# Output projection of the mixer regrouped to three, two and three row tiles, with new PSUM banks, engine split and step schedule around it

A Trainium2 kernel in raw Bass, reviewed for correctness before it was run.

## The reference

~~~python
import math
import jax, jax.numpy as jnp
from jax import lax
import numpy as np
D_MODEL = 1024
BATCH = 1
SEQ = 1024
DEPTH = 1
HEAD_DIM = 64
POOL_WINDOWS = (2, 4, 8, 16)
POOL_GROUP_DIM = D_MODEL // 16
POOL_DIM = len(POOL_WINDOWS) * POOL_GROUP_DIM
ATTN_GROUPS = ((128, 1), (512, 4), (2048, 16))
N_ATTN_HEADS = (D_MODEL - POOL_DIM) // HEAD_DIM
HEADS_PER_GROUP = N_ATTN_HEADS // len(ATTN_GROUPS)
ATTN_DIM = N_ATTN_HEADS * HEAD_DIM
D_MIX = POOL_DIM + ATTN_DIM
D_IN = POOL_DIM + 3 * ATTN_DIM
D_FF = 64 * int(math.ceil(8 * D_MODEL / (3 * 64)))
RMS_EPS = 1e-6
kernel_name = "hymba_pool_dilated_alibi_macaron"
def alibi_slopes():
    s = np.array([2.0 ** (-8.0 * (i + 1) / N_ATTN_HEADS) for i in range(N_ATTN_HEADS)], np.float32)
    return jnp.asarray(s)
def rmsnorm(x, g):
    xf = x.astype(jnp.float32)
    y = xf * lax.rsqrt(jnp.mean(xf * xf, axis=-1, keepdims=True) + RMS_EPS)
    return (y * g.astype(jnp.float32)).astype(x.dtype)
def swiglu(h, w_gate, w_up, w_down):
    return (jax.nn.silu(h @ w_gate) * (h @ w_up)) @ w_down
def pool_mixer(u, w_lin, scale):
    B, S, _ = u.shape
    G = len(POOL_WINDOWS)
    uf = u.astype(jnp.float32).reshape(B, S, G, POOL_GROUP_DIM)
    csum = jnp.concatenate([jnp.zeros((B, 1, G, POOL_GROUP_DIM), jnp.float32),
                            jnp.cumsum(uf, axis=1)], axis=1)
    t = jnp.arange(S)
    outs = []
    for g, w in enumerate(POOL_WINDOWS):
        lo = jnp.clip(t - w // 2, 0, S)
        hi = jnp.clip(t - w // 2 + w, 0, S)
        cg = csum[:, :, g]
        win_sum = jnp.take(cg, hi, axis=1) - jnp.take(cg, lo, axis=1)
        mean = win_sum / (hi - lo).astype(jnp.float32)[None, :, None]
        outs.append(mean - uf[:, :, g])
    y = jnp.stack(outs, axis=2).astype(u.dtype)
    y = jnp.einsum('bsgc,gce->bsge', y, w_lin)
    return y.reshape(B, S, POOL_DIM) * scale
def dilated_window_attention(q, k, v, window, dilation, slopes):
    B, S, H, Dh = q.shape
    n_side = (window // 2) // dilation
    blk = n_side
    L = S // dilation
    nb = -(-L // blk)
    Lp = nb * blk
    def to_sub(a):
        return a.reshape(B, L, dilation, H, Dh).transpose(0, 2, 1, 3, 4).reshape(B * dilation, L, H, Dh)
    def windows(a):
        a = jnp.pad(to_sub(a), ((0, 0), (blk, Lp - L + blk), (0, 0), (0, 0)))
        a = a.reshape(-1, nb + 2, blk, H, Dh)
        return jnp.concatenate([a[:, :-2], a[:, 1:-1], a[:, 2:]], axis=2)
    qs = jnp.pad(to_sub(q), ((0, 0), (0, Lp - L), (0, 0), (0, 0))).reshape(-1, nb, blk, H, Dh)
    kw, vw = windows(k), windows(v)
    rel = jnp.arange(3 * blk)[None, :] - blk - jnp.arange(blk)[:, None]
    key_idx = (jnp.arange(nb)[:, None] - 1) * blk + jnp.arange(3 * blk)[None, :]
    valid = (jnp.abs(rel) <= n_side)[None] & ((key_idx >= 0) & (key_idx < L))[:, None, :]
    dist = (jnp.abs(rel) * dilation).astype(jnp.float32)
    bias = -slopes.astype(jnp.float32)[:, None, None] * dist[None]
    s = jnp.einsum('znqhd,znkhd->znhqk', qs, kw).astype(jnp.float32) * (Dh ** -0.5)
    s = jnp.where(valid[None, :, None], s + bias[None, None], -jnp.inf)
    m = jnp.max(s, axis=-1, keepdims=True)
    p = jnp.exp(s - m)
    den = jnp.sum(p, axis=-1)
    o = jnp.einsum('znhqk,znkhd->znqhd', p, vw.astype(jnp.float32))
    den_t = jnp.swapaxes(den, 2, 3)
    o = o / den_t[..., None]
    lse = jnp.swapaxes(m[..., 0], 2, 3) + jnp.log(den_t)
    def from_sub(a):
        a = a.reshape((B, dilation, Lp) + a.shape[3:])[:, :, :L]
        a = jnp.swapaxes(a, 1, 2)
        return a.reshape((B, S) + a.shape[3:])
    return from_sub(o), from_sub(lse)
def attention_mixer(q, k, v):
    B, S = q.shape[:2]
    slopes = alibi_slopes()
    outs, lses = [], []
    for gi, (window, dilation) in enumerate(ATTN_GROUPS):
        hs = slice(gi * HEADS_PER_GROUP, (gi + 1) * HEADS_PER_GROUP)
        o, lse = dilated_window_attention(q[:, :, hs], k[:, :, hs], v[:, :, hs],
                                          window, dilation, slopes[hs])
        outs.append(o)
        lses.append(lse)
    alpha = jax.nn.softmax(jnp.stack(lses, axis=0), axis=0)
    o = jnp.concatenate([outs[g] * alpha[g][..., None] for g in range(len(ATTN_GROUPS))], axis=2)
    return o.reshape(B, S, ATTN_DIM).astype(q.dtype)
def setup_inputs(seed: int = 0) -> dict:
    key = jax.random.key(seed)
    ks = jax.random.split(key, 20)
    f32 = jnp.float32
    def nrm(k, shape, fan_in):
        return jax.random.normal(k, shape, f32) * (fan_in ** -0.5)
    def gain(k, n):
        return 1.0 + 0.02 * jax.random.normal(k, (DEPTH, n), f32)
    return {
        "x": jax.random.normal(ks[0], (BATCH, SEQ, D_MODEL), f32),
        "g_ffn1_pre": gain(ks[1], D_MODEL),
        "w1_gate": nrm(ks[2], (DEPTH, D_MODEL, D_FF), D_MODEL),
        "w1_up": nrm(ks[3], (DEPTH, D_MODEL, D_FF), D_MODEL),
        "w1_down": nrm(ks[4], (DEPTH, D_FF, D_MODEL), D_FF),
        "g_ffn1_post": gain(ks[5], D_MODEL),
        "g_mix_pre": gain(ks[6], D_MODEL),
        "w_in": nrm(ks[7], (DEPTH, D_MODEL, D_IN), D_MODEL),
        "w_pool_lin": nrm(ks[8], (DEPTH, len(POOL_WINDOWS), POOL_GROUP_DIM, POOL_GROUP_DIM), POOL_GROUP_DIM),
        "pool_scale": gain(ks[9], POOL_DIM),
        "w_out": nrm(ks[10], (DEPTH, D_MIX, D_MODEL), D_MIX),
        "g_mix_post": gain(ks[11], D_MODEL),
        "g_ffn2_pre": gain(ks[12], D_MODEL),
        "w2_gate": nrm(ks[13], (DEPTH, D_MODEL, D_FF), D_MODEL),
        "w2_up": nrm(ks[14], (DEPTH, D_MODEL, D_FF), D_MODEL),
        "w2_down": nrm(ks[15], (DEPTH, D_FF, D_MODEL), D_FF),
        "g_ffn2_post": gain(ks[16], D_MODEL),
    }
def reference(x, g_ffn1_pre, w1_gate, w1_up, w1_down, g_ffn1_post, g_mix_pre, w_in,
              w_pool_lin, pool_scale, w_out, g_mix_post, g_ffn2_pre, w2_gate, w2_up,
              w2_down, g_ffn2_post):
    B, S, _ = x.shape
    for l in range(DEPTH):
        x = x + 0.5 * rmsnorm(swiglu(rmsnorm(x, g_ffn1_pre[l]), w1_gate[l], w1_up[l], w1_down[l]),
                              g_ffn1_post[l])
        h = rmsnorm(x, g_mix_pre[l])
        z = h @ w_in[l]
        u = z[..., :POOL_DIM]
        qkv = z[..., POOL_DIM:].reshape(B, S, 3, N_ATTN_HEADS, HEAD_DIM)
        a_pool = pool_mixer(u, w_pool_lin[l], pool_scale[l])
        a_attn = attention_mixer(qkv[:, :, 0], qkv[:, :, 1], qkv[:, :, 2])
        mix = jnp.concatenate([a_pool.astype(x.dtype), a_attn.astype(x.dtype)], axis=-1) @ w_out[l]
        x = x + rmsnorm(mix, g_mix_post[l])
        x = x + 0.5 * rmsnorm(swiglu(rmsnorm(x, g_ffn2_pre[l]), w2_gate[l], w2_up[l], w2_down[l]),
                              g_ffn2_post[l])
    return x
_drawn_inputs = setup_inputs
def setup_inputs(seed=0):
    import zlib
    import numpy as np
    out = dict(_drawn_inputs(seed))
    spreads = {}
    factors = {'g_ffn1_pre': 3.802,
     'g_ffn1_post': 5.631,
     'g_mix_pre': 3.698,
     'pool_scale': 12.003,
     'g_mix_post': 11.96,
     'g_ffn2_pre': 20.5,
     'g_ffn2_post': 36.563}
    for name, (base, spread) in spreads.items():
        noise = np.random.default_rng([zlib.crc32(name.encode()), seed]).standard_normal(out[name].shape)
        drawn = base * np.exp(spread * noise) if base else spread * noise
        out[name] = __import__('jax').numpy.asarray(drawn.astype(out[name].dtype))
    for name, factor in factors.items():
        out[name] = (out[name] * factor).astype(out[name].dtype)
    return out
~~~

## The kernel before

This version passed the check below.

Parts that the change does not touch are left out, as marked.

~~~python
from contextlib import ExitStack
import numpy as np
import concourse.bass as bass
from concourse import mybir
F32 = mybir.dt.float32
F32R = mybir.dt.float32r
ALU = mybir.AluOpType
ACT = mybir.ActivationFunctionType
AX = mybir.AxisListType
P = 128
SEQ, D = 1024, 1024
HALF = SEQ // 2
HT = HALF // P
NT = SEQ // P
DT = D // P
FF = 64 * -(-8 * D // (3 * 64))
HEAD = 64
NGROUP, HPG = 3, 4
POOL_DIM = D // 4
POOL_WINDOWS = (2, 4, 8, 16)
DILATION = (1, 4, 16)
N_HEADS = NGROUP * HPG
SIDE = 64
RMS_EPS = 1e-6
QK_SCALE = HEAD ** -0.5
MASKED = 1e30
NTILES = NGROUP * NT
PAD = max(POOL_WINDOWS) // 2
SLOPES = [float(np.float32(2.0 ** (-8.0 * (i + 1) / N_HEADS))) for i in range(N_HEADS)]
STAT_EXP = 7
POOL_STEPS = 1 + 2 * (2 + 4) + 4 * len(POOL_WINDOWS)
GP, PAIRS, PROD, HALF_D = 10, 11, 7, DT // 2
UNITS = 2 * GP
TAIL0 = 2 * P * GP
TAIL = FF - TAIL0 - P
X_T, Y_T, Z_T = range(3)
FIRST_G = [(X_T, 0), (Y_T, 0), (Z_T, 0)], [(Z_T, 1), (X_T, 1), (Y_T, 1)]
FIRST_M = [(0, 0), (1, 0), (0, 4), (1, 4), (0, 3), (1, 3), (0, 2), (1, 2), (0, 1), (1, 1), (0, 5), (1, 5), (0, 6), (1, 6)]
M_ORDER = FIRST_M + [(n, k) for n in range(2, UNITS) for k in range(PROD)]
M_STEPS = len(M_ORDER)
G_STEPS, D_STEPS = M_STEPS + 6, PAIRS * PROD
M_FRONT = 4
M_AT = {nk: m + 3 if m < M_FRONT else m + 6 for m, nk in enumerate(M_ORDER)}
TAIL_AT = {(X_T, 0): 0, (Y_T, 0): 1, (Z_T, 0): 2, (Z_T, 1): 7, (X_T, 1): 8, (Y_T, 1): 9}
TAIL_BANK = {(X_T, 0): 7, (Y_T, 0): 6, (Z_T, 0): 7, (Z_T, 1): 1, (X_T, 1): 5, (Y_T, 1): 1}
FIRST_STEPS = M_AT[2, 0]
G_BANK = (0, 1, 2, 3, 0, 1, 3)
OP_A11, OP_A12, OP_S2, OP_S3, OP_S1, OP_A22, OP_S4 = range(7)
OP_A21 = OP_S2
X_OP = (OP_A11, OP_S2, OP_S3, OP_S1, OP_A12, OP_A22, OP_S4)
T_AT = {1: 1, 2: 2, 3: 0, 5: 3}
T_USER = (3, 1, 2, 5)
T_LIST = [(0, 0), (0, 1), (1, 0), (0, 2), (1, 2), (0, 3), (1, 1), (1, 3)]\
    + [(n, t) for n in range(2, UNITS) for t in (0, 2, 1, 3)]
T_NO = {nt: i + 1 for i, nt in enumerate(T_LIST)}
POST_LIST = [(0, 1), (0, 2), (0, 3), (1, 1), (1, 2), (1, 3), (0, 4), (1, 4), (0, 5), (1, 5)]\
    + [(n, e) for n in range(2, UNITS) for e in range(1, 6)]
POST_NO = {ne: i + 1 for i, ne in enumerate(POST_LIST)}
POSTS = len(POST_LIST)
TURN2_AFTER = {0: 0, 1: 1, 3: 2, 4: 3}
TURN1_BANK, TURN2_BANK = (6, 0, 2, 4), (2, 0, 2, 6)
S_LIST = [(o, i) for o in (OP_S3, OP_S1, OP_S2, OP_S4) for i in range(HT)]
S_NO = {x: i + 1 for i, x in enumerate(S_LIST)}
N_S = len(S_LIST)
B11, B12, B21, B22 = range(4)
T_DOWN = [(B22,), (B21, "+", B22), (B21, "-", B11), (B12, "-", B22), (B21,), (B11,), (B12,)]
D_BANK = (4, 0, 0, 4, 0, 4, 0)
ON_TOP = (2, 6)
HALF_ROWS = (0, 1, 2)
FIRST_J = (1,) + (0,) * (PROD - 1)
SUM_AT = [sum(1 for t in T_DOWN[:q] if len(t) == 3) for q in range(PROD + 1)]
D_SUMS = SUM_AT[-1] * PAIRS
AHEAD = {4: 0, 6: 1}
U_SUMS = [(0, "+", 1), (2, "+", 1), (2, "-", 0), (0, "+", 3), (3, "-", 1)]
H_OF = (7, 8, 1, 0, 4, 5, 6)
C11, C12, C21, C22 = range(4)
ACT_EVAC = [((C11, -1.0), (C12, 1.0)), ((C21, -1.0),), (), ((C22, 1.0),), (), (), ()]
DVE_EVAC = [(), (), ((C11, "+"), (C21, "+")), ((C12, "+"),), ((C11, "+"),), ((C21, "+"), (C22, "-")), ((C22, "+"),)]
W_GROUPS = [(0, 1), (1, 3), (3, 5), (5, 8), (8, 11)]
SQ1_AT, Z_AT, NEW_AT, SQ2_AT, NORM_AT = (0, 1, 2, 3), (2, 4, 6, 9), (3, 5, 7, 10), (4, 6, 8, 11), (6, 8, 10, 13)
TURN_AT, TURN_BANK, LO_AT, EVAC_AT = (14, 15, 17, 18), (4, 6, 4, 6), (15, 16, 18, 19), (11, 12, 12, 13)
RING, ST = 6, 6
LAST_PARTS = [(slice(0, D),)] * (HT - 1) + [(slice(0, HALF), slice(HALF, D))]
RAW_SLOTS = 4
IN_UNITS = (POOL_DIM + 3 * N_HEADS * HEAD) // P
OUT_UNITS = DT
OUT_TILES = [(0, 1), (2, 3, 4), (5, 6, 7)]
def down_step(d):
    q, j = divmod(d, PAIRS)
    return q, (j + FIRST_J[q]) % PAIRS
_sizes = [G_STEPS, D_STEPS, IN_UNITS, IN_UNITS, 3 * OUT_UNITS, G_STEPS, D_STEPS]
_starts = [sum(_sizes[:n]) for n in range(len(_sizes) + 1)]
G0, D0 = [_starts[0], _starts[5]], [_starts[1], _starts[6]]
IN_U0, OUT_U0, STEPS_ALL = [_starts[2], _starts[3]], _starts[4], _starts[-1]
D_SLOT = (1, 2, 0)
LATE = 5
LATE0 = D_STEPS - LATE
LATE_AHEAD = {LATE0 - 3: (LATE0 - 1, LATE0), LATE0 - 2: (LATE0 + 1, LATE0 + 2), LATE0 - 1: (LATE0 + 3,), LATE0: (LATE0 + 4,)}
_groups = [2 + 6 * a + 2 * g + e for g in range(NGROUP) for a in range(3) for e in range(2)]
IN_COLS = [_groups + [0, 1], [0, 1] + _groups]
Q_FFN, Q_MIX = (0, 16), 8
R_FFN, R_MIX = (0, 16), 8
OUT_SQ1, OUT_NEW, OUT_SQ2 = (7, 8, 16, 17, 19), (8, 9, 17, 18, 21), (9, 10, 18, 19, 22)
OUT_NORM, OUT_TURN = (10, 11, 19, 20), (12, 14, 20, 22)
EARLY = len(OUT_SQ1)
FILL, FILL_BANK = (6, 0, 8, 3, 14), (5, 5, 5, 5, 6)
STEPS = NTILES + 3
SCHEDULE = {
    (6, "mid"): [("step", 0)],
    (7, "mid"): [("step", 1)], (8, "mid"): [("step", 2)],
    (8, "end"): [("v", b) for b in range(0, 4)],
    (9, "mid"): [("between", 0)],
    (9, "end"): [("step", 3)],
# ... lines 114 to 117 left out
    (14, "mid"): [("v", 4)], (14, "end"): [("v", 5)],
    (15, "mid"): [("v", 6)], (15, "end"): [("v", 7)],
    (16, "mid"): [("step", 11)], (16, "end"): [("step", 12)],
    (17, "mid"): [("step", 13)], (17, "end"): [("step", 14)],
    (18, "mid"): [("step", 15)], (18, "end"): [("step", 16)],
    (19, "mid"): [("wh", 0), ("wl", 0), ("stat", 8), ("step", 17)], (19, "end"): [("stat", 9), ("step", 18)],
}
AFTER_IN = [("nat", 0), ("v", 8), ("wh", 1), ("step", 19), ("wl", 1), ("v", 9), ("pool", 0), ("step", 20), ("v", 10), ("pool", 1),
            ("step", 21), ("xh", 0), ("v", 11), ("pool", 2), ("step", 22), ("xl", 0), ("pool", 3), ("stat", 19),
            ("step", 23), ("unit", 0), ("stat", 20), ("xh", 1), ("step", 24), ("nat", 1), ("step", 25), ("step", 26)]
SCORES_FIRST = 19
LAST_VALUES = 2
HI_AT, LO_AT_ROW = 0, 32
OUT_EARLY = OUT_UNITS - 1
POOL_LO = (5, 6, 7)
V_NO, POOL_NO = (*range(8), 11, 12, 14, 16), (13, 15, 17, 18)
STAT_NO = {8: (1, 0), 9: (1, 1), 19: (2, 0), 20: (2, 1)}
TR_NAT, TR_ROWS, TR_END = (10, 21), 22, 36
SPREAD_IN = {l: (20 + 2 * l, 21 + 2 * l) for l in range(2, OUT_UNITS)}
TR_BANK = [4 + b for b in range(4)] + [7] * 7 + [5, 7] * 5 + [5] + [7, 4, 5, 6] * 3 + [7, 4]
TR_ON_DVE = (1, 3, 4, 5, 7, 10, 11, 16, 21, *range(22, TR_END))
TR_ON_ACT = [b not in TR_ON_DVE for b in range(TR_END)]
def s_banks(n):
    return 0 if n >= 19 and n % 2 else 2
def natural(ap, g, c):
    if g == 0:
        return ap[:, c * HALF:(c + 1) * HALF]
    d = DILATION[g]
    n = d // 2
# ... lines 147 to 157 left out
def layer_program(nc, io, out, xs1, xs2):
    hd = nc.dram_tensor("hd_dram", (PROD, PAIRS, P, HALF), F32).ap()
    ctx = ExitStack()
    with ctx:
        def sb(name, shape, dt=F32):
            return ctx.enter_context(nc.sbuf_tensor(name, shape, dt))
        def over(kb, name, shape, dt=F32):
            with ExitStack() as st:
                if kb:
                    st.enter_context(nc.sbuf_tensor("in_front_of_" + name, [P, 256 * kb], F32))
                return st.enter_context(nc.sbuf_tensor(name, shape, dt))
        def sem(name):
            return ctx.enter_context(nc.semaphore(name))
# ... lines 171 to 187 left out
        with ExitStack() as st:
            st.enter_context(nc.sbuf_tensor("in_front_of_wins", [P, 4 * D], F32))
            wins = [st.enter_context(nc.sbuf_tensor(f"win{n}", [P, PAD + SEQ], F32)) for n in (0, 1)]
# ... lines 191 to 226 left out
        with ExitStack() as st:
            st.enter_context(nc.sbuf_tensor("in_front_of_probsT", [P, 136 * 256 + 2 * (PAD + SEQ)], F32))
            probsT = st.enter_context(nc.sbuf_tensor("probsT", [P, 2, 2, HPG * P], F32))
# ... lines 230 to 237 left out
        ps = ctx.enter_context(nc.psum_tensor("ps", [P, 8, 512], F32))
# ... lines 239 to 308 left out
        pT_done = sem("pT_done")
        pT_act = sem("pT_act")
        pT_dve = sem("pT_dve")
        pv_done = sem("pv_done")
        o_done = sem("o_done")
        between_in = sem("between_in")
        stat_step = sem("stat_step")
        stat_exp = sem("stat_exp")
        coef_done = sem("coef_done")
        pool_lo = sem("pool_lo")
        rows_hi = sem("rows_hi")
        spread_in = sem("spread_in")
        w_hi_done = sem("w_hi_done")
        pool_step = sem("pool_step")
        zeroed = sem("zeroed")
        def wait(eng, s, n):
            if n > 0:
                eng.wait_ge(s, n)
        def unit_slot(n):
# ... lines 328 to 333 left out
        def t_tile(n, t):
            return t_sum[:, t, :].rearrange("p (a f) -> p a f", a=HALF_D)
        def small(slot, part):
            at = slot % 2 * HALF
            return ring[:, slot // 2, part, at:at + HALF].rearrange("p (a f) -> p a f", a=HALF_D)
        def big(slot, part):
            return ring[:, slot, part, :]
        def d_ops(p, d):
# ... lines 342 to 345 left out
        def d_ahead(p, d):
            if p and d >= LATE0 - 3:
                return LATE_AHEAD.get(d, ())
            return (d + 2,) if d + 2 < D_STEPS else ()
        def out_slot(u):
            return (u - IN_U0[0]) % 2 if u < OUT_U0 else (u - OUT_U0) % 3
        def g_bank(n, k):
# ... lines 353 to 403 left out
        def s_sum(o, i):
            y = y1 if o in (OP_S2, OP_S3) else y0
            at = slice(0, HALF) if o in (OP_S1, OP_S2) else slice(HALF, D)
            return y[:, i, at]
        def x_split(q, part):
            i = q % NT
            cols = bass.ds(i % HT * P, P)
# ... lines 411 to 416 left out
        def x_stored(eng, r):
            eng.wait_ge(x_out[r % 2], 16 * (r // 2 + 1))
        def tr_copied(eng, b):
            on_act = TR_ON_ACT[b]
            eng.wait_ge(tr_act if on_act else tr_dve, sum(1 for a in TR_ON_ACT[:b + 1] if a == on_act))
# ... lines 422 to 446 left out
        def _(sp):
            def load_tail(p, t):
                if p:
                    sp.wait_ge(lo_done, G0[1] + t - RAW_SLOTS + 1)
                dst = raw[:, t, :].rearrange("p (a f) -> p a f", a=DT)
                for c, name in enumerate((("gate",), ("up",), ("gate", "up"))[t]):
# ... lines 453 to 465 left out
            def store_tail(p):
                for x in sorted(H_OF):
                    if x < 4:
                        tail_ready(sp, p, x)
                    else:
                        sp.wait_ge(u_done, 5 * PAIRS * p + x - 3)
                    sp.dma_start(hd[H_OF.index(x), 0, :, :], tail_operand(x)).then_inc(h_out, 16)
            def store_h(p, j):
                sp.wait_ge(h_out, 16 * PROD * (PAIRS * p + j + 1))
                for x in sorted(H_OF):
                    if x < 4:
                        sp.wait_ge(h_done, 4 * (GP * p + j) + x + 1)
                    else:
                        sp.wait_ge(u_done, 5 * (PAIRS * p + j + 1) + x - 3)
                    sp.dma_start(hd[H_OF.index(x), j + 1, :, :], h_operand(x)).then_inc(h_out, 16)
            def gate_up(p):
                load_unit(p, 0)
# ... lines 483 to 504 left out
            def load_down(p, b, g):
                j0, j1 = W_GROUPS[g]
                w, cols = io[f"w{p + 1}_down"], slice(b % 2 * HALF, (b % 2 + 1) * HALF)
                if j0 == 0:
                    rows = (P, TAIL)[b // 2]
                    r0 = TAIL0 + b // 2 * P
                    sp.dma_start(wd_block(b, 0)[0:rows, :], w[r0:r0 + rows, cols]).then_inc(wd_in[b][g], 16)
                    if rows == TAIL:
                        sp.dma_start(wd_block(b, 0)[TAIL:P, :], w[r0:r0 + rows, cols]).then_inc(wd_in[b][g], 16)
                    return
                dst = wd12[j0 // 5][:, j0 % 5:j0 % 5 + j1 - j0, :] if b == B12 else wd[b][:, j0:j1, :]
# ... lines 516 to 540 left out
            def load_proj(u, dst, src):
                k = u - IN_U0[0]
                sp.wait_ge(lo_done, D0[0] if k < RAW_SLOTS else u - RAW_SLOTS + 1)
                sp.dma_start(dst(raw[:, k % RAW_SLOTS, :]), src).then_inc(p_loaded[k % RAW_SLOTS], 16)
            def project():
                for hf in (0, 1):
# ... lines 547 to 574 left out
        def _(act):
            def hi_tail(p, t):
                if p:
                    act.wait_ge(tr_done, TR_END)
                act.wait_ge(tail_in[t], (16, 16, 32)[t] * (p + 1))
                act.activation(tail_w[t][:, 0, :], raw[:, t, :], ACT.Copy).then_inc(hi_done, 1)
            def hi_g(p, m):
                n, k = M_ORDER[m]
# ... lines 583 to 593 left out
            def hi_d(p, d):
# ... lines 595 to 611 left out
                a.then_inc(hi_done, 1)
            def hi_proj(u):
                k = u - IN_U0[0]
                act.wait_ge(p_loaded[k % RAW_SLOTS], 16 * (k // RAW_SLOTS + 1))
                if u < OUT_U0 + 2:
                    act.wait_ge(used, D0[0] + D_STEPS - 2 + k if k < 2 else u - 1)
# ... lines 618 to 622 left out
                act.activation(big(out_slot(u), 0), raw[:, k % RAW_SLOTS, :], ACT.Copy)\
                   .then_inc(hi_done if u < OUT_U0 else w_hi_done, 1)
            squares = [0, 0]
            def x_load(r):
# ... lines 627 to 631 left out
                if r in (R_MIX, R_MIX + 1):
                    act.wait_ge(pT_done, NTILES)
                if r in (R_FFN[1], R_FFN[1] + 1):
                    act.wait_ge(lo_done, D0[1])
# ... lines 636 to 668 left out
            def x_hi(q, bank):
# ... lines 670 to 674 left out
                a.then_inc(xhi_done, 1)
            def x_copy(q, bank, late=False):
                if late:
                    act.wait_ge(xlo_done, q + 1)
# ... lines 679 to 909 left out
                    elif what == "stat" and TR_ON_ACT[n]:
                        copy_stat(tr_copy, n)
            def joint_softmax():
                act.wait_ge(stat_step, STAT_EXP)
                e = nat[:, 0, :, :].rearrange("p g n -> p (g n)")
                act.activation(e, e, ACT.Exp).then_inc(stat_exp, 1)
                for n in range(NTILES - LAST_VALUES, NTILES):
                    act.wait_ge(pv_done, n + 1)
                    act.activation(o_tile(n), o_values(), ACT.Copy).then_inc(o_done, 1)
                for c in (0, 1):
                    act.wait_ge(tr_done, TR_ROWS + c + 1)
                    act.activation(coef_rows[:, c * HALF:(c + 1) * HALF], ps[:, TR_BANK[TR_ROWS + c], :], ACT.Copy)\
                       .then_inc(rows_hi, 1)
                hi_proj(OUT_U0 + 2)
                out_x_hi(2)
                hi_proj(OUT_U0 + 3)
                for l in range(3, OUT_UNITS - 1):
                    hi_proj(OUT_U0 + l + 1)
                    out_x_hi(l)
            def out_x_hi(n):
                tiles = OUT_TILES[n // OUT_UNITS]
                if n < OUT_UNITS:
                    for b in POOL_NO[2 * n:2 * n + 2] if n < 2 else SPREAD_IN[n]:
                        tr_copied(act, b)
                act.wait_ge(used, OUT_U0 + n - 2)
                x = mixT[:, n % OUT_UNITS, tiles[0] * P:(tiles[-1] + 1) * P]
                act.activation(hs_out[0][:, n % 3, 0:x.shape[-1]], x, ACT.Copy).then_inc(hi_done, 1)
            def out_hi(n):
                hi_proj(OUT_U0 + n)
                out_x_hi(n)
            def evac_mix(part):
                for b, i in enumerate(OUT_TILES[part]):
                    if b < len(OUT_TILES[part]) - 1:
                        act.wait_ge(mix_fin, sum(len(t) - 1 for t in OUT_TILES[:part]) + b + 1)
                    else:
                        act.wait_ge(used, OUT_U0 + OUT_UNITS * (part + 1))
                    act.activation(y_tile(i)[:, 0:HALF], ps[:, 2 * b, :], ACT.Copy).then_inc(mix_act, 1)
            def project_out():
# ... lines 948 to 1016 left out
        def _(dve):
# ... lines 1018 to 1056 left out
            def x_norm(q, g_pre):
# ... lines 1058 to 1062 left out
                dve.scalar_tensor_tensor(out=dst, in0=y_tile(i), scalar=r2[:, i:i + 1], in1=g_pre[:, :], op0=ALU.mult,
                                         op1=ALU.mult).then_inc(xn_done, 1)
            def x_lo(q, bank, copied=False):
                dve.wait_ge(xhi_done, q + 1)
                if copied:
# ... lines 1068 to 1072 left out
            def split_first(p, i):
# ... lines 1074 to 1077 left out
                if p and i >= 2:
                    x_stored(dve, R_MIX + HT + i)
                dve.tensor_tensor(s_sum(OP_S3, i), y0[:, i, 0:HALF], ps[:, bank, :], ALU.subtract).then_inc(s3_done, 1)
            def split_rest(p, i):
                q, bank = Q_FFN[p] + HT + i, TURN2_BANK[i]
                x_second_lo(q, bank, 1)
                dve.wait_ge(s3_done, HT * p + i + 1)
                dve.tensor_tensor(s_sum(OP_S2, i), ps[:, bank + 1, :], s_sum(OP_S3, i), ALU.subtract).then_inc(xlo_done, 1)
            def x_second_lo(q, bank, b):
                dve.tensor_tensor(x_split(q, 1)[b], x_turned(bank, b), x_split(q, 0)[b].bitcast(F32), ALU.subtract)
# ... lines 1088 to 1090 left out
            def s_14(p, i):
                dve.wait_ge(xlo_done, Q_FFN[p] + HT + i + 1)
                dve.tensor_tensor(s_sum(OP_S1, i), s_sum(OP_S2, i), s_sum(OP_S1, i), ALU.add).then_inc(s14_done, 1)
                dve.tensor_tensor(s_sum(OP_S4, i), s_sum(OP_S4, i), s_sum(OP_S2, i), ALU.subtract).then_inc(s14_done, 1)
            def s_lo(p, o):
                for i in range(HT):
                    dve.wait_ge(shi_done, N_S * p + S_NO[o, i])
                    cols = slice(i * P, (i + 1) * P)
                    dve.tensor_tensor(xg[:, o, 1, :, cols], s_sum(o, i).rearrange("p (a c) -> p a c", a=HALF_D),
                                      xg[:, o, 0, :, cols].bitcast(F32), ALU.subtract).then_inc(slo_done, 1)
            def combine(p, n, e):
                j = n // 2
# ... lines 1103 to 1227 left out
            def evac(p, q, i):
# ... lines 1229 to 1235 left out
                for n, (c, sign) in enumerate(DVE_EVAC[q]):
# ... lines 1237 to 1243 left out
                    y, m = y_at(c, i), ps[:, d_bank(q, i), :]
                    dve.tensor_tensor(y, y, m, ALU.add if sign == "+" else ALU.subtract).then_inc(y_dve, 1)
            def t_ahead(p, q, j):
                dst = wd_block(T_DOWN[q][0], j)
# ... lines 1248 to 1317 left out
            def maxima(n):
# ... lines 1319 to 1329 left out
                dve.tensor_reduce(stats[:, n, 0, :], probs[:, n % 2, :, 0:nk], AX.X, ALU.max,
                                  negate=True).then_inc(smax_done, 1)
            def copy_values(n):
                dve.wait_ge(pv_done, n + 1)
                dve.tensor_copy(o_tile(n), o_values()).then_inc(o_done, 1)
            def items(todo):
                for what, n in todo:
                    if what == "step":
                        if 0 <= n - 2 < NTILES:
                            dve.wait_ge(pT_done, n - 1)
                            c = 1 if n - 2 < 2 * NT else 0
                            dve.tensor_copy(probsT[:, n % 2, c, :], ps[:, 4 + c, :]).then_inc(pT_dve, 1)
                        if SCORES_FIRST <= n < NTILES:
                            maxima(n)
# ... lines 1344 to 1355 left out
                    elif what == "stat" and not TR_ON_ACT[n]:
                        copy_stat(tr_copy, n)
            def scale_out(l):
                g, w = (l - 2) // 2, l % 2
                if l == 2:
                    dve.wait_ge(o_done, NTILES)
                for c, b in enumerate(SPREAD_IN[l]):
                    dve.wait_ge(tr_done, b + 1)
                    dve.tensor_tensor(in_token_order(mixT[:, l, c * HALF:(c + 1) * HALF], g), o_half(g, w, c),
                                      in_token_order(ps[:, TR_BANK[b], :], g), ALU.mult).then_inc(tr_dve, 1)
            steps = [0]
            def step(ins):
# ... lines 1368 to 1395 left out
            def joint_softmax():
# ... lines 1397 to 1404 left out
                step(dve.reciprocal(m_all[:, :], den_sum[:, :]))
                all_steps()
                dve.wait_ge(zeroed, 3)
                for at in (HI_AT, LO_AT_ROW):
                    dve.tensor_tensor(coef[:, :, at:at + N_HEADS].rearrange("p j (g h) -> p g j h", h=HPG),
                                      nat[:, 0, :, :].rearrange("p g (j h) -> p g j h", h=HPG),
                                      each(m_all[:, :]).rearrange("p g (j h) -> p g j h", h=HPG), ALU.mult)\
                       .then_inc(coef_done, 1)
                out_x_lo(1)
                for c in (0, 1):
                    cols = slice(c * HALF, (c + 1) * HALF)
                    dve.wait_ge(rows_hi, c + 1)
                    r = slice(LO_AT_ROW, LO_AT_ROW + N_HEADS)
                    dve.tensor_tensor(coef_rows[r, cols], ps[r, TR_BANK[TR_ROWS + c], :],
                                      coef_rows[r, cols].bitcast(F32), ALU.subtract).then_inc(tr_dve, 1)
                out_w_lo(2)
                scale_out(2)
                out_x_lo(2)
                out_w_lo(3)
                scale_out(3)
                out_x_lo(3)
                out_w_lo(4)
                for l in range(4, OUT_UNITS):
                    scale_out(l)
                    if l < OUT_UNITS - 1:
                        out_x_lo(l)
            def out_w_lo(n):
                dve.wait_ge(w_hi_done, n + 1)
                w_lo(OUT_U0 + n)
            def out_x_lo(n):
                tiles = OUT_TILES[n // OUT_UNITS]
                x = mixT[:, n % OUT_UNITS, tiles[0] * P:(tiles[-1] + 1) * P]
                c = x.shape[-1]
                dve.wait_ge(hi_done, OUT_U0 + n + 1)
                if n in POOL_LO:
                    dve.wait_ge(pool_lo, POOL_LO.index(n) + 1)
                dve.tensor_tensor(hs_out[1][:, n % 3, 0:c], x, hs_out[0][:, n % 3, 0:c].bitcast(F32), ALU.subtract)\
                   .then_inc(lo_done, 1)
            def out_lo(n):
                out_w_lo(n)
                out_x_lo(n)
            def evac_mix(part):
                for b, i in enumerate(OUT_TILES[part]):
                    if b < len(OUT_TILES[part]) - 1:
                        dve.wait_ge(mix_fin, sum(len(t) - 1 for t in OUT_TILES[:part]) + b + 1)
                    else:
                        dve.wait_ge(used, OUT_U0 + OUT_UNITS * (part + 1))
                    dve.tensor_copy(y_tile(i)[:, HALF:D], ps[:, 2 * b + 1, :]).then_inc(mix_dve, 1)
            def project_out():
# ... lines 1454 to 1532 left out
        def _(pool):
# ... lines 1534 to 1544 left out
            def scale_x(q):
                pool.wait_ge(sq2_done, q + 1)
                rstd(ss2, ms2, r2, q % NT, ms2_done, q, False).then_inc(r2_done, 1)
            def gains(post_to, post_of, pre_to=None, pre_of=None):
                if post_of:
                    pool.dma_start(post_to[:, :], io[post_of].to_broadcast([P, D])).then_inc(g_in, 16)
                if pre_of:
                    pool.dma_start(pre_to[:, :], io[pre_of].to_broadcast([P, D])).then_inc(g_in, 16)
            def t_add(p, n, t):
# ... lines 1554 to 1563 left out
                x, y = ((b[B12], b[B11]), (b[B22], t_tile(n, 0)), (b[B22], b[B12]), (t_tile(n, 1), b[B21]))[t]
                pool.tensor_tensor(t_tile(n, t), x, y, ALU.subtract).then_inc(t_done, 1)
            def pad(p, no, ap, last, count):
                pool.wait_ge(last, count)
                pool.memset(ap[TAIL:P, :], 0.0).then_inc(pad_done, 1)
                pool.wait_ge(pad_done, 3 * p + no)
            def tail_sums(p):
                for x, (a, op, b) in enumerate(U_SUMS):
# ... lines 1572 to 1576 left out
                    pool.tensor_tensor(tail_operand(4 + x), tail_operand(a), tail_operand(b),
                                       ALU.add if op == "+" else ALU.subtract).then_inc(u_done, 1)
            def h_sums(p, j):
                for x, (a, op, b) in enumerate(U_SUMS[:2] if j == GP - 1 else U_SUMS):
                    pool.wait_ge(h_done, 4 * (GP * p + j) + max(a, b) + 1)
                    pool.tensor_tensor(h_operand(4 + x), hst[:, a, :], hst[:, b, :],
                                       ALU.add if op == "+" else ALU.subtract).then_inc(u_done, 1)
            def first_steps(p):
                if p:
# ... lines 1586 to 1606 left out
            def t_down(p, d):
# ... lines 1608 to 1613 left out
                if half_rows(d) and q == 2:
                    pool.wait_ge(st_in[d % ST], st_count(p, d))
                    top, low = slice(0, TAIL), slice(TAIL, P)
                    pool.tensor_tensor(st_op[top, d % ST, HALF:D], wd_block(x, j)[top, :], wd_block(y, j)[top, :],
                                       ALU.subtract).then_inc(top_done, 1)
                    pool.wait_ge(t2_done, D_SUMS * p + PAIRS)
                    pool.wait_ge(top_done, p + 1)
                    pool.tensor_tensor(st_op[low, d % ST, HALF:D], wd_block(x, j)[low, :], st_op[low, d % ST, HALF:D],
                                       ALU.subtract).then_inc(t2_done, 1)
                    pool.wait_ge(t2_done, D_SUMS * p + PAIRS + 1)
                    return
                if j == 0 and q == 3:
                    wd22_padded(pool, p)
                pool.tensor_tensor(st_op[:, d % ST, HALF:D], wd_block(x, j), wd_block(y, j),
                                  ALU.add if op == "+" else ALU.subtract).then_inc(t2_done, 1)
            def down(p):
                pool.wait_ge(h_out, 16 * PROD * PAIRS * (p + 1))
# ... lines 1631 to 1648 left out
            def pooling():
# ... lines 1650 to 1655 left out
                END = PAD + SEQ
# ... lines 1657 to 1681 left out
            def pool_weights():
                pool.wait_ge(used, IN_U0[1])
                pool.memset(sel_w[:, :, :], 0.0).then_inc(zeroed, 1)
                pool.wait_ge(zeroed, 2)
# ... lines 1686 to 1698 left out
            zero_rows()
            pool.wait_ge(used, OUT_U0)
            pool.memset(coef[:, :, :], 0.0).then_inc(zeroed, 1)
            pool.memset(spread_w[:, :].bitcast(F32), 0.0).then_inc(zeroed, 1)
            pool.wait_ge(zeroed, 4)
            for n, at in enumerate((HI_AT, LO_AT_ROW)):
                r = slice(at, at + N_HEADS)
                pool.tensor_copy(spread_w[r, :].rearrange("p (h e) -> p h e", e=HEAD),
                                 ident[r, r].rearrange("p (h o) -> p h o", o=1)
                                 .to_broadcast([N_HEADS, N_HEADS, HEAD])).then_inc(spread_in, 1)
                pool.wait_ge(spread_in, n + 1)
            pool.wait_ge(pv_done, NTILES)
            gains(g_post_r, "g_mix_post", g_pre_r, "g_ffn2_pre")
            for n in POOL_LO:
                u = OUT_U0 + n
                pool.wait_ge(w_hi_done, n + 1)
                pool.tensor_tensor(big(out_slot(u), 1), raw[:, (u - IN_U0[0]) % RAW_SLOTS, :],
                                   big(out_slot(u), 0).bitcast(F32), ALU.subtract).then_inc(pool_lo, 1)
            pool.wait_ge(g_in, 64)
            for tiles in ((0, 1), (2, 3), (4,)):
                for i in tiles:
                    scale_of_y(R_MIX + i)
                for i in tiles:
                    scale_x(Q_FFN[1] + i)
            for i in range(EARLY, NT):
                scale_of_y(R_MIX + i)
            for i in range(EARLY, NT):
                scale_x(Q_FFN[1] + i)
            gate_up(1)
# ... lines 1728 to 1737 left out
        def _(pe):
# ... lines 1739 to 1972 left out
            def turn_v(v):
# ... lines 1974 to 1976 left out
                if v < 2:
                    pe.wait_ge(pT_dve, 1)
                    pe.wait_ge(pT_act, 1)
                if v == 8:
                    pe.wait_ge(pT_dve, 2 * NT)
                bank = tr_bank(V_NO[v])
                for e in range(2):
# ... lines 1984 to 2019 left out
            def turn(n):
                vs = window(n)[1]
                pe.wait_ge(exp_done, n + 1)
                if n >= 1:
                    pe.wait_ge(pT_dve, n)
                    pe.wait_ge(pT_act, min(n, 2 * NT))
                if n == 1:
# ... lines 2027 to 2033 left out
            def values(n):
                vs = window(n)[1]
                pe.wait_ge(pT_dve, n + 1)
                pe.wait_ge(pT_act, min(n + 1, 2 * NT))
                v = (3, 7, 8 + n % NT // 2)[n // NT]
# ... lines 2039 to 2043 left out
                if n >= 1:
                    pe.wait_ge(o_done, n)
                for w in (0, 1):
                    for c, v in enumerate(vs):
# ... lines 2048 to 2061 left out
            def items(todo):
                for what, n in todo:
                    if what == "v":
                        turn_v(n)
                    elif what == "stat":
                        turn_stat(n)
                    elif what == "pool":
                        pool_linear(n)
                    elif what == "nat":
                        turn_back(n)
                    elif what == "unit":
                        out_unit(n)
                    elif what == "step":
                        if 0 <= n - 2 < NTILES:
                            turn(n - 2)
                        if SCORES_FIRST <= n < NTILES:
                            scores(n)
                        if 0 <= n - 3 < NTILES:
                            values(n - 3)
                        if n < SCORES_FIRST:
                            scores(n)
            def pool_linear(t):
# ... lines 2084 to 2087 left out
                pe.matmul(ps[:, bank, :], sel_w[:, tt, :], u_pad[:, tt, PAD + c * HALF:PAD + (c + 1) * HALF],
                          start=True, stop=True).then_inc(tr_done, 1)
            def turn_back(k):
                b = TR_NAT[k]
# ... lines 2092 to 2095 left out
                for j in range(NT):
                    n = j * 2 * HPG
                    mm = pe.transpose(ps[:, bank, n:n + 2 * HPG], rows_[k][:, j * P:(j + 1) * P],
                                      ident[0:2 * HPG, 0:2 * HPG])
                mm.then_inc(tr_done, 1)
            def turn_coefficients():
                pe.wait_ge(coef_done, 2)
                for b in (TR_ROWS, TR_ROWS + 1):
                    bank = tr_bank(b)
                    for T in range(4):
                        mm = pe.transpose(ps[:, bank, T * P:(T + 1) * P], coef[:, 4 * (b - TR_ROWS) + T, :], ident[:, :])
                    mm.then_inc(tr_done, 1)
            def spread_coefficients(l):
                for c, b in enumerate(SPREAD_IN[l]):
                    bank = tr_bank(b)
                    if TR_BANK[b] == 6 and l == 2:
                        pe.wait_ge(o_done, NTILES)
                    if l == 2:
                        tr_copied(pe, TR_ROWS + c)
                    w, cols = spread_w[:, (l - 2) * P:(l - 1) * P], slice(c * HALF, (c + 1) * HALF)
                    pe.matmul(ps[:, bank, :], w, coef_rows[:, cols], start=True, stop=True).then_inc(tr_done, 1)
            def out_unit(n, only=None):
                part, l = n // OUT_UNITS, n % OUT_UNITS
                u, tiles = OUT_U0 + n, OUT_TILES[part]
                pe.wait_ge(lo_done, u + 1)
                b = out_slot(u)
                for m in only or ((1, 0) if n == 0 else range(len(tiles))):
                    if n == 0:
                        pe.wait_ge(smax_done, NTILES - m)
                    if l == 0 and part and m < len(OUT_TILES[part - 1]):
                        i = OUT_TILES[part - 1][m]
                        pe.wait_ge(mix_act, i + 1)
                        pe.wait_ge(mix_dve, i + 1)
                    hi, lo = (h[:, b, m * P:(m + 1) * P] for h in hs_out)
                    for c in (0, 1):
                        acc, cols = ps[:, 2 * m + c, :], slice(c * HALF, (c + 1) * HALF)
                        pe.matmul(acc, hi, big(b, 0)[:, cols], start=(l == 0), stop=False)
                        pe.matmul(acc, hi, big(b, 1)[:, cols], start=False, stop=False)
                        mm = pe.matmul(acc, lo, big(b, 0)[:, cols], start=False, stop=(l == OUT_UNITS - 1))
                    if l == OUT_UNITS - 1 and m < len(tiles) - 1:
                        mm.then_inc(mix_fin, 1)
                if only != (1,):
                    mm.then_inc(used, 1)
            def project_out():
                pe.wait_ge(pT_act, 2 * NT)
                pe.wait_ge(pT_dve, NTILES)
                turn_coefficients()
                out_unit(1, (1,))
                pe.wait_ge(spread_in, 2)
                spread_coefficients(2)
                out_unit(1, (0,))
                spread_coefficients(3)
                for n in range(2, 3 * OUT_UNITS):
                    for i in range(HT):
                        if n == OUT_TURN[i]:
                            turn_x(Q_FFN[1] + i, 6)
                    out_unit(n)
                    if 2 <= n < OUT_UNITS - 2:
                        spread_coefficients(n + 2)
            pe.wait_ge(ident_in, 16)
            for i in range(HT):
                fill(i)
                turn_x(i, TURN1_BANK[i])
            pe.wait_ge(xlo_done, 1)
            pe.wait_ge(xcopy_done, 1)
            fill(HT)
            gate_up(0)
            down(0)
# ... lines 2164 to 2184 left out
def kernel(**inputs):
# ... lines 2186 to 2197 left out
    io = {n: nc.dram_tensor(f"in_{n}_dram", a.shape, F32, kind="ExternalInput").ap() for n, a in arrays.items()}
    out = nc.dram_tensor("out_dram", (SEQ, D), F32, kind="ExternalOutput").ap()
    xs1 = nc.dram_tensor("xs1_dram", (SEQ, D), F32).ap()
    xs2 = nc.dram_tensor("xs2_dram", (SEQ, D), F32).ap()
# ... lines 2202 to 2205 left out
~~~

## The change

The first pass of the output projection now takes three row tiles instead of two, and the second pass takes two, so that normalisation of the early tiles spreads evenly over the remaining steps. Tile 2 accumulates in banks 4 and 5. The coefficient transposes and spreads therefore move to banks 7 and 6, and unit 0's third tile is issued in two pieces as those banks come free. The low parts of weight units 5 to 7 move from GpSimd to VectorE, and each scaled half of `mixT` is awaited only where its columns are read.

~~~diff
--- before.py
+++ after.py
@@ -83,9 +83,9 @@
 LAST_PARTS = [(slice(0, D),)] * (HT - 1) + [(slice(0, HALF), slice(HALF, D))]
 RAW_SLOTS = 4
 IN_UNITS = (POOL_DIM + 3 * N_HEADS * HEAD) // P
 OUT_UNITS = DT
-OUT_TILES = [(0, 1), (2, 3, 4), (5, 6, 7)]
+OUT_TILES = [(0, 1, 2), (3, 4), (5, 6, 7)]
 def down_step(d):
     q, j = divmod(d, PAIRS)
     return q, (j + FIRST_J[q]) % PAIRS
 _sizes = [G_STEPS, D_STEPS, IN_UNITS, IN_UNITS, 3 * OUT_UNITS, G_STEPS, D_STEPS]
@@ -99,10 +99,10 @@
 _groups = [2 + 6 * a + 2 * g + e for g in range(NGROUP) for a in range(3) for e in range(2)]
 IN_COLS = [_groups + [0, 1], [0, 1] + _groups]
 Q_FFN, Q_MIX = (0, 16), 8
 R_FFN, R_MIX = (0, 16), 8
-OUT_SQ1, OUT_NEW, OUT_SQ2 = (7, 8, 16, 17, 19), (8, 9, 17, 18, 21), (9, 10, 18, 19, 22)
-OUT_NORM, OUT_TURN = (10, 11, 19, 20), (12, 14, 20, 22)
+OUT_SQ1, OUT_NEW, OUT_SQ2 = (7, 8, 9, 17, 18), (9, 12, 15, 18, 21), (10, 13, 16, 19, 22)
+OUT_NORM, OUT_TURN = (11, 14, 17, 20), (14, 16, 19, 22)
 EARLY = len(OUT_SQ1)
 FILL, FILL_BANK = (6, 0, 8, 3, 14), (5, 5, 5, 5, 6)
 STEPS = NTILES + 3
 SCHEDULE = {
@@ -123,19 +123,19 @@
     (19, "mid"): [("wh", 0), ("wl", 0), ("stat", 8), ("step", 17)], (19, "end"): [("stat", 9), ("step", 18)],
 }
 AFTER_IN = [("nat", 0), ("v", 8), ("wh", 1), ("step", 19), ("wl", 1), ("v", 9), ("pool", 0), ("step", 20), ("v", 10), ("pool", 1),
             ("step", 21), ("xh", 0), ("v", 11), ("pool", 2), ("step", 22), ("xl", 0), ("pool", 3), ("stat", 19),
-            ("step", 23), ("unit", 0), ("stat", 20), ("xh", 1), ("step", 24), ("nat", 1), ("step", 25), ("step", 26)]
+            ("step", 23), ("unit", 0), ("stat", 20), ("xh", 1), ("step", 24), ("nat", 1), ("step", 25), ("third", 1),
+            ("step", 26)]
 SCORES_FIRST = 19
 LAST_VALUES = 2
 HI_AT, LO_AT_ROW = 0, 32
 OUT_EARLY = OUT_UNITS - 1
-POOL_LO = (5, 6, 7)
 V_NO, POOL_NO = (*range(8), 11, 12, 14, 16), (13, 15, 17, 18)
 STAT_NO = {8: (1, 0), 9: (1, 1), 19: (2, 0), 20: (2, 1)}
 TR_NAT, TR_ROWS, TR_END = (10, 21), 22, 36
 SPREAD_IN = {l: (20 + 2 * l, 21 + 2 * l) for l in range(2, OUT_UNITS)}
-TR_BANK = [4 + b for b in range(4)] + [7] * 7 + [5, 7] * 5 + [5] + [7, 4, 5, 6] * 3 + [7, 4]
+TR_BANK = [4 + b for b in range(4)] + [7] * 7 + [5, 7] * 5 + [5] + [7, 6] * 7
 TR_ON_DVE = (1, 3, 4, 5, 7, 10, 11, 16, 21, *range(22, TR_END))
 TR_ON_ACT = [b not in TR_ON_DVE for b in range(TR_END)]
 def s_banks(n):
     return 0 if n >= 19 and n % 2 else 2
@@ -314,9 +314,8 @@
         between_in = sem("between_in")
         stat_step = sem("stat_step")
         stat_exp = sem("stat_exp")
         coef_done = sem("coef_done")
-        pool_lo = sem("pool_lo")
         rows_hi = sem("rows_hi")
         spread_in = sem("spread_in")
         w_hi_done = sem("w_hi_done")
         pool_step = sem("pool_step")
@@ -915,23 +914,24 @@
                 act.activation(e, e, ACT.Exp).then_inc(stat_exp, 1)
                 for n in range(NTILES - LAST_VALUES, NTILES):
                     act.wait_ge(pv_done, n + 1)
                     act.activation(o_tile(n), o_values(), ACT.Copy).then_inc(o_done, 1)
+                hi_proj(OUT_U0 + 2)
                 for c in (0, 1):
                     act.wait_ge(tr_done, TR_ROWS + c + 1)
                     act.activation(coef_rows[:, c * HALF:(c + 1) * HALF], ps[:, TR_BANK[TR_ROWS + c], :], ACT.Copy)\
                        .then_inc(rows_hi, 1)
-                hi_proj(OUT_U0 + 2)
-                out_x_hi(2)
-                hi_proj(OUT_U0 + 3)
-                for l in range(3, OUT_UNITS - 1):
+                for l in range(2, OUT_UNITS - 1):
                     hi_proj(OUT_U0 + l + 1)
                     out_x_hi(l)
             def out_x_hi(n):
                 tiles = OUT_TILES[n // OUT_UNITS]
-                if n < OUT_UNITS:
-                    for b in POOL_NO[2 * n:2 * n + 2] if n < 2 else SPREAD_IN[n]:
+                l = n % OUT_UNITS
+                if n < 2:
+                    for b in POOL_NO[2 * n:2 * n + 2]:
                         tr_copied(act, b)
+                elif l >= 2:
+                    tr_copied(act, SPREAD_IN[l][n != l])
                 act.wait_ge(used, OUT_U0 + n - 2)
                 x = mixT[:, n % OUT_UNITS, tiles[0] * P:(tiles[-1] + 1) * P]
                 act.activation(hs_out[0][:, n % 3, 0:x.shape[-1]], x, ACT.Copy).then_inc(hi_done, 1)
             def out_hi(n):
@@ -1410,23 +1410,19 @@
                                       nat[:, 0, :, :].rearrange("p g (j h) -> p g j h", h=HPG),
                                       each(m_all[:, :]).rearrange("p g (j h) -> p g j h", h=HPG), ALU.mult)\
                        .then_inc(coef_done, 1)
                 out_x_lo(1)
+                out_w_lo(2)
                 for c in (0, 1):
                     cols = slice(c * HALF, (c + 1) * HALF)
                     dve.wait_ge(rows_hi, c + 1)
                     r = slice(LO_AT_ROW, LO_AT_ROW + N_HEADS)
                     dve.tensor_tensor(coef_rows[r, cols], ps[r, TR_BANK[TR_ROWS + c], :],
                                       coef_rows[r, cols].bitcast(F32), ALU.subtract).then_inc(tr_dve, 1)
-                out_w_lo(2)
-                scale_out(2)
-                out_x_lo(2)
-                out_w_lo(3)
-                scale_out(3)
-                out_x_lo(3)
-                out_w_lo(4)
-                for l in range(4, OUT_UNITS):
+                for l in range(2, OUT_UNITS):
                     scale_out(l)
+                    if l > 2:
+                        out_w_lo(l)
                     if l < OUT_UNITS - 1:
                         out_x_lo(l)
             def out_w_lo(n):
                 dve.wait_ge(w_hi_done, n + 1)
@@ -1435,10 +1431,8 @@
                 tiles = OUT_TILES[n // OUT_UNITS]
                 x = mixT[:, n % OUT_UNITS, tiles[0] * P:(tiles[-1] + 1) * P]
                 c = x.shape[-1]
                 dve.wait_ge(hi_done, OUT_U0 + n + 1)
-                if n in POOL_LO:
-                    dve.wait_ge(pool_lo, POOL_LO.index(n) + 1)
                 dve.tensor_tensor(hs_out[1][:, n % 3, 0:c], x, hs_out[0][:, n % 3, 0:c].bitcast(F32), ALU.subtract)\
                    .then_inc(lo_done, 1)
             def out_lo(n):
                 out_w_lo(n)
@@ -1708,15 +1702,10 @@
                                  .to_broadcast([N_HEADS, N_HEADS, HEAD])).then_inc(spread_in, 1)
                 pool.wait_ge(spread_in, n + 1)
             pool.wait_ge(pv_done, NTILES)
             gains(g_post_r, "g_mix_post", g_pre_r, "g_ffn2_pre")
-            for n in POOL_LO:
-                u = OUT_U0 + n
-                pool.wait_ge(w_hi_done, n + 1)
-                pool.tensor_tensor(big(out_slot(u), 1), raw[:, (u - IN_U0[0]) % RAW_SLOTS, :],
-                                   big(out_slot(u), 0).bitcast(F32), ALU.subtract).then_inc(pool_lo, 1)
             pool.wait_ge(g_in, 64)
-            for tiles in ((0, 1), (2, 3), (4,)):
+            for tiles in ((0, 1, 2), (3, 4)):
                 for i in tiles:
                     scale_of_y(R_MIX + i)
                 for i in tiles:
                     scale_x(Q_FFN[1] + i)
@@ -2069,9 +2058,11 @@
                         pool_linear(n)
                     elif what == "nat":
                         turn_back(n)
                     elif what == "unit":
-                        out_unit(n)
+                        out_unit(n, [(m, c) for m in (1, 0) for c in (0, 1)], False)
+                    elif what == "third":
+                        out_unit(0, [(2, n)], False)
                     elif what == "step":
                         if 0 <= n - 2 < NTILES:
                             turn(n - 2)
                         if SCORES_FIRST <= n < NTILES:
@@ -2101,58 +2092,61 @@
             def turn_coefficients():
                 pe.wait_ge(coef_done, 2)
                 for b in (TR_ROWS, TR_ROWS + 1):
                     bank = tr_bank(b)
+                    if bank == 6:
+                        pe.wait_ge(o_done, NTILES)
                     for T in range(4):
                         mm = pe.transpose(ps[:, bank, T * P:(T + 1) * P], coef[:, 4 * (b - TR_ROWS) + T, :], ident[:, :])
                     mm.then_inc(tr_done, 1)
             def spread_coefficients(l):
                 for c, b in enumerate(SPREAD_IN[l]):
                     bank = tr_bank(b)
-                    if TR_BANK[b] == 6 and l == 2:
-                        pe.wait_ge(o_done, NTILES)
                     if l == 2:
                         tr_copied(pe, TR_ROWS + c)
                     w, cols = spread_w[:, (l - 2) * P:(l - 1) * P], slice(c * HALF, (c + 1) * HALF)
                     pe.matmul(ps[:, bank, :], w, coef_rows[:, cols], start=True, stop=True).then_inc(tr_done, 1)
-            def out_unit(n, only=None):
+            def out_unit(n, only=None, closes=True):
                 part, l = n // OUT_UNITS, n % OUT_UNITS
                 u, tiles = OUT_U0 + n, OUT_TILES[part]
                 pe.wait_ge(lo_done, u + 1)
                 b = out_slot(u)
-                for m in only or ((1, 0) if n == 0 else range(len(tiles))):
-                    if n == 0:
+                for m, c in only or [(m, c) for m in range(len(tiles)) for c in (0, 1)]:
+                    if n == 0 and m < 2:
                         pe.wait_ge(smax_done, NTILES - m)
-                    if l == 0 and part and m < len(OUT_TILES[part - 1]):
+                    if n == 0 and (m, c) == (2, 0):
+                        pe.wait_ge(pT_dve, NTILES)
+                    if n == 0 and (m, c) == (2, 1):
+                        tr_copied(pe, TR_NAT[1])
+                    if l == 0 and part and c == 0 and m < len(OUT_TILES[part - 1]):
                         i = OUT_TILES[part - 1][m]
                         pe.wait_ge(mix_act, i + 1)
                         pe.wait_ge(mix_dve, i + 1)
                     hi, lo = (h[:, b, m * P:(m + 1) * P] for h in hs_out)
-                    for c in (0, 1):
-                        acc, cols = ps[:, 2 * m + c, :], slice(c * HALF, (c + 1) * HALF)
-                        pe.matmul(acc, hi, big(b, 0)[:, cols], start=(l == 0), stop=False)
-                        pe.matmul(acc, hi, big(b, 1)[:, cols], start=False, stop=False)
-                        mm = pe.matmul(acc, lo, big(b, 0)[:, cols], start=False, stop=(l == OUT_UNITS - 1))
-                    if l == OUT_UNITS - 1 and m < len(tiles) - 1:
+                    acc, cols = ps[:, 2 * m + c, :], slice(c * HALF, (c + 1) * HALF)
+                    pe.matmul(acc, hi, big(b, 0)[:, cols], start=(l == 0), stop=False)
+                    pe.matmul(acc, hi, big(b, 1)[:, cols], start=False, stop=False)
+                    mm = pe.matmul(acc, lo, big(b, 0)[:, cols], start=False, stop=(l == OUT_UNITS - 1))
+                    if l == OUT_UNITS - 1 and m < len(tiles) - 1 and c == 1:
                         mm.then_inc(mix_fin, 1)
-                if only != (1,):
+                if closes:
                     mm.then_inc(used, 1)
             def project_out():
                 pe.wait_ge(pT_act, 2 * NT)
                 pe.wait_ge(pT_dve, NTILES)
+                out_unit(0, [(2, 0)])
                 turn_coefficients()
-                out_unit(1, (1,))
+                out_unit(1, [(1, 0), (1, 1)], False)
                 pe.wait_ge(spread_in, 2)
                 spread_coefficients(2)
-                out_unit(1, (0,))
-                spread_coefficients(3)
+                out_unit(1, [(0, 0), (0, 1), (2, 0), (2, 1)])
                 for n in range(2, 3 * OUT_UNITS):
                     for i in range(HT):
                         if n == OUT_TURN[i]:
                             turn_x(Q_FFN[1] + i, 6)
+                    if n < OUT_UNITS - 1:
+                        spread_coefficients(n + 1)
                     out_unit(n)
-                    if 2 <= n < OUT_UNITS - 2:
-                        spread_coefficients(n + 2)
             pe.wait_ge(ident_in, 16)
             for i in range(HT):
                 fill(i)
                 turn_x(i, TURN1_BANK[i])
~~~

## The check

The check is the build for the chip, then a run in the instruction-level simulator with its race detector on. The run must end, and the outputs must be finite and agree with the reference within bounds. The ways it can end:

A. it passes
B. a data race: two accesses to the same memory (SBUF, PSUM or DRAM) that nothing orders, a PSUM bank conflict among them
C. a semaphore race: a wait that different increments can meet, or an increment or clear that is not ordered with a wait and can change what the wait sees
D. deadlock or hang: instructions wait on each other for ever, whether the build finds the cycle, the simulator stops, or the run times out
E. NaN or inf turns up in an output or on the way
F. wrong values: finite, but they differ from the reference by more than the check allows
G. a read of memory that was never written or still holds another tile's data, or an access out of bounds
H. the build refuses the kernel: no space, an operand or instruction that the hardware rules do not allow, or a check of the builder such as low-precision accumulation
I. the chip stops the program with an error

## The review, before the run

**Banks 4 and 5 (new accumulators).**
- Bank 5 is last used by TR 21 (`TR_NAT[1]`). The piece `(2, 1)` waits `tr_copied(pe, TR_NAT[1])`.
- Bank 4 is last used by the turn of probability tile 23. The piece `(2, 0)` waits `pT_dve` 24.
- From TR 22 on, `TR_BANK` is `[7, 6] * 7`, so nothing else writes banks 4 or 5 during part 0. The list still has 4+7+10+1+14 = 36 entries.

**Bank 6.** It holds the attention values until ScalarE copies value 23. TR 23 is the first coefficient transpose put there, and `turn_coefficients` waits `o_done` 24 for it. Later users alternate 7 and 6, and from TR 26 on `scale_out` copies each two TRs back. `tr_bank` is not shown, but it evidently waits for the bank's previous copy. `turn_x` at step 14 comes after `scale_out(7)` through the normalised tile.

**Coverage and `used`.**
- Unit 0 is (1,0), (1,1), (0,0), (0,1), then (2,1), then (2,0). Only the last closes.
- Unit 1 is split the same way and closes once, so `used` still rises by 24.
- Its first increment comes later. ScalarE needs it for unit 3's slot, and PE reaches it without needing anything ScalarE does after copying value 22.

**Deadlock around the softmax.**
- ScalarE runs exp, values 22 and 23, `hi_proj(2)`, the coefficient rows, then the loop.
- VectorE runs `out_x_lo(1)`, `out_w_lo(2)`, the low rows, then `scale_out(l)`, `out_w_lo(l)`, `out_x_lo(l)`.
- `out_w_lo(2)` needs only `hi_proj(2)`, which now precedes the rows.
- PE issues spread `n + 1` before unit `n`, for n = 2..6, so l = 3..7 are all covered. Each spread waits for the copy of the previous l, which does not need unit `n`. No cycle was found.

**`mixT` halves.** Part 0 reads columns 0:384, inside half 0, and waits `SPREAD_IN[l][0]`. Parts 1 and 2 wait index 1, and the in-order `tr_dve` count covers both halves. Pool units 0 and 1 wait for both copies at n < 2.

**Evacuation counts.**
- `mix_fin` rises 2, 1, 2, and the waits are 1, 2 / 3 / 4, 5.
- Part 1 waits for tiles 0 and 1. Part 2 waits for tiles 3 and 4.
- Part 2's banks 4 and 5 need tile 2 evacuated. `mix_act` and `mix_dve` of at least 4 already imply it.

**Low weight parts.** Every `out_w_lo(n)` for n = 2..7 precedes `out_x_lo(n)` on VectorE, so `lo_done` publishes both. SP reloads a raw slot only after that count. Removing `pool_lo` leaves no visible wait on it.

**Schedule tables.**
- Per tile, SQ1 < NEW < SQ2 < NORM < TURN holds: 7, 9, 10, 11, 14; 8, 12, 13, 14, 16; 9, 15, 16, 17, 19; 17, 18, 19, 20, 22.
- The smallest TURN gap is still 2 steps, and NORM is still 1 step after SQ2.
- GpSimd's order y0 y1 y2 x0 x1 x2 y3 y4 x3 x4 fits. x0 needs SQ1 of tile 2 at step 9, before NORM at 11. y3 needs SQ1 at 17, before NEW at 18.

**PSUM flags and numerics.** Each (m, c) piece has its own bank and sets `start` only at l = 0. By the Trainium skill's page "PSUM — Partial Sum Buffer", a starting matmul clears the written bits of its whole bank. The split therefore cannot disturb another accumulator. The arithmetic is unchanged.

**Least trusted.** Two things rest on memory maps and waits in omitted lines.
- `hi_proj(OUT_U0 + 2)` now writes ring slot 2 before the coefficients are turned. It is still after `pv_done` 24, which covers probabilities and values. It would race only if softmax temporaries lay in that slot.
- `hs_out` slots 0 and 1 are now filled to 384 columns while attention still runs. The old code wrote 256 columns of the same slots then, so their region was probably already dead.

`y_tile(2)` is also written one part earlier. Its shown predecessors are finished by `used` = `OUT_U0 + 8`.

A 0.70, B 0.11, C 0.02, D 0.08, E 0.01, F 0.03, G 0.02, H 0.02, I 0.01

Forecast: A

## The result

The version passed the check. It also gave the right result on a Trainium2 chip.

## Why

The version passed the simulator check and gave the right result on a chip. No run with a part left out is shown, so the slips below are read from the code and were not run.

**Banks 4 and 5.** Tile 2 accumulates in `ps[:, 2 * m + c, :]` with m = 2.
- `TR_BANK` has 4 + 7 + 10 + 1 = 22 entries before its tail. TR 21 is therefore in bank 5, and TRs 22 to 35 use only banks 7 and 6.
- The bank 5 piece waits `tr_copied(pe, TR_NAT[1])`. The bank 4 piece waits `pe.wait_ge(pT_dve, NTILES)`. The last group's probability copies use only c = 0, which is bank 4, and run on VectorE.
- With the old tail `[7, 4, 5, 6] * 3 + [7, 4]`, TR 23 would have gone to bank 4 right after the `(2, 0)` piece of unit 0. It would have wiped that contribution.

**Bank 6.** The first coefficient transpose placed here is TR 23.
- `if bank == 6: pe.wait_ge(o_done, NTILES)` moved with it from the spreads.
- On the printed lines, `coef_done` would not replace that wait. Within `joint_softmax`, ScalarE raises `stat_exp` before it copies values 22 and 23.

**`used`.** Unit 0 is issued in three calls and unit 1 in two. Only the last call of each closes.
- Had `("third", 1)` also closed, the count would run one ahead. `OUT_U0 + 8` would then be met after unit 6.
- `evac_mix` could then read the last tile of part 0 before unit 7 had been added.

**Piece order.** Every bank gets its unit 0 piece, with `start=(l == 0)`, before its unit 1 piece on the same in-order queue. The PSUM page of the Trainium skill says that a starting matmul clears the written bits of its own bank only, and each piece has a bank to itself.

**Spreads.** The loop issues spread `n + 1` before unit `n` while `n < OUT_UNITS - 1`, so n = 2..6 gives l = 3..7.
- The old bound, `OUT_UNITS - 2`, would have lost l = 7.
- VectorE would then have stood in `scale_out(7)`, ahead of its low part for unit 7, waiting for `tr_done`.
- PE, past the place where that spread belonged, would have stood in unit 7 waiting for `lo_done` from VectorE.

**Early half of `mixT`.** Tiles 0 to 2 cover columns 0:384, all inside the first half of 512. Waiting only `SPREAD_IN[l][0]` is therefore enough. `out_x_lo` gets the same order through `hi_done`. Part 1 crosses column 512 and waits for index 1.

**Evacuation.** `mix_fin` rises only at c == 1: 2, 1 and 2 times. The waits are 1, 2, then 3, then 4, 5. In part 2 the third tile has no wait of its own, but `mix_act` and `mix_dve` of at least 5, awaited for tile 4, include tile 2.

**GpSimd order.** The groups became `((0, 1, 2), (3, 4))`. With the old grouping, the second scale of tile 2 would come after the first scale of tile 3. That needs tile 3's square at step 17, the very step of tile 2's normalisation.

**Not settled.** The omitted lines hold `tr_bank`, some of the waits in `hi_proj`, those in `turn_x`, and most of the memory layout. The clean run found no clash from the earlier `hi_proj(OUT_U0 + 2)` or the wider `hs_out` slots. It does not show which wait or layout choice ensures this.

## On a chip

The check counts a PSUM bank conflict among its data races, and it reported none. By the Trainium skill's page "PSUM — Partial Sum Buffer", the chip itself neither arbitrates nor stalls when two engines touch one bank and quadrant at the same moment but reports an error, and colliding reads mostly return wrong data. Here a Trainium2 run also gave the right result, which agrees with the new use of banks 4 to 7 for that run.

## The review in hindsight

The forecast was right. The deciding steps were the bank trace, which placed TR 21 and the last probability copies before the new accumulators, and the walk of ScalarE, VectorE and PE through the softmax, which ended in "No cycle was found."

One link deserves spelling out: "`turn_x` at step 14 comes after `scale_out(7)` through the normalised tile". After the change, `out_x_hi(7)` awaits, of its two spread copies, the one of TR 34 in bank 7. The copy of TR 35, the last read of bank 6 before `turn_x`, is no longer covered by that `tr_copied` wait. What remains in the printed code is VectorE's program order: `scale_out(7)` stands before the later VectorE work that unit 7 and the normalised tile need. The review's link is right on that reading, since the normalised tile is VectorE work, but it did not name the program order it rests on. `turn_x` may have a wait of its own in the omitted lines.

The two places it trusted least, the early ring slot write and the wider `hs_out` slots, proved clean.

## What to carry to other kernels

When an accumulator moves to new PSUM banks, list every earlier and later user of those banks, and check that each wait protecting a displaced user moved along with it. When one work unit is split into several calls, check that the completion count rises exactly once, at the last of them to be issued, and recount every wait that uses it. When a wait is narrowed to half of a buffer, compare the columns actually read with the half boundary, and look for other users that had relied on the wider wait.
